# A change to a kernel

A Trainium2 kernel in Tile. Each change is traced through the code before it is run; then its result is given, and at the end why.

## The inputs

From the reference program:

~~~python
D_MODEL = 1024
BATCH = 1
SEQ = 1024
DEPTH = 1
N_MEM = 256
EPS = 1e-6
MLSTM_HEADS = 4
MLSTM_HEAD_DIM = D_MODEL // 4
MLSTM_WIDTH = MLSTM_HEADS * MLSTM_HEAD_DIM
QKV_BLOCK = 4
CONV_WIDTH = 4
CHUNK = 64
ATTN_HEADS = 8
ATTN_HEAD_DIM = D_MODEL // 16
ATTN_WIDTH = ATTN_HEADS * ATTN_HEAD_DIM
ROPE_DIM = ATTN_HEAD_DIM // 4
ROPE_THETA = 500000.0
DILATED_PATTERNS = ((128, 1), (512, 4), (2048, 16))
BAND_BLOCK = 128
XATTN_HEADS = 4
XATTN_HEAD_DIM = D_MODEL // 8
XATTN_WIDTH = XATTN_HEADS * XATTN_HEAD_DIM
MIX_WIDTH = MLSTM_WIDTH + ATTN_WIDTH + XATTN_WIDTH
IN_SIZES = [MLSTM_WIDTH] * 3 + [ATTN_WIDTH] * 4 + [XATTN_WIDTH] * 2
IN_WIDTH = sum(IN_SIZES)
IN_OFFSETS = [int(o) for o in np.cumsum(IN_SIZES)[:-1]]
kernel_name = "hymba_mlstm_dilated_memory_block"
_first_inputs = setup_inputs
_narrow_inputs = setup_inputs
~~~

The reference program's inputs, by name, type and shape:

~~~text
x: float32 [1, 1024, 1024]
mem: float32 [1, 256, 1024]
g_norm: float32 [1, 1024]
w_in: float32 [1, 1024, 6144]
conv_w: float32 [1, 4, 1024]
conv_b: float32 [1, 1024]
w_q_blk: float32 [1, 256, 4, 4]
w_k_blk: float32 [1, 256, 4, 4]
w_v_blk: float32 [1, 256, 4, 4]
w_gate: float32 [1, 3072, 8]
b_gate: float32 [1, 8]
g_head: float32 [1, 1024]
skip: float32 [1, 1024]
g_mem: float32 [1, 1024]
w_mem_kv: float32 [1, 1024, 1024]
w_out: float32 [1, 2048, 1024]
g_final: float32 [1024]
~~~

## The kernel

This version passes the check below.

~~~python
from contextlib import ExitStack
import numpy as np
import concourse.bass as bass
import concourse.tile as tile
from concourse import mybir
from concourse._compat import with_exitstack
F32 = mybir.dt.float32
F32R = mybir.dt.float32r
I32 = mybir.dt.int32
AF = mybir.ActivationFunctionType
ALU = mybir.AluOpType
AX = mybir.AxisListType
P = 128
T = 1024
FILL_AT = [[1, 0, 0, 0], [1, 0, 0, 0], [1, 0, 0, 0], [1, 1, 0, 0]]
FILL_GATE = 2
FILL_HEAD = (1, 2)
KC = 8
EPS = 1e-6
ADD, SUB, MUL, MAX, MIN = ALU.add, ALU.subtract, ALU.mult, ALU.max, ALU.min
@with_exitstack
def hymba_kernel(ctx: ExitStack, tc: tile.TileContext, x, mem, chv, w_all, w_out,
                 wbd, wgt, bgt, g_fin, c_mask, c_cos, c_sin, c_id, c_tri, c_bd,
                 out, dbg=None):
    nc = tc.nc
    V, S, G, PE = nc.vector, nc.scalar, nc.gpsimd, nc.tensor
    base = ctx.enter_context(tc.tile_pool(name="base", bufs=1))
    ps = ctx.enter_context(tc.tile_pool(name="ps", bufs=1, space=bass.MemoryType.PSUM))
    dr = ctx.enter_context(tc.tile_pool(name="dr", bufs=1, space=bass.MemoryType.DRAM))
    def dump(name, ap):
        if dbg is not None and name in dbg:
            nc.sync.dma_start(dbg[name], ap)
    uid = [0]
    def nm(s):
        uid[0] += 1
        return f"{s}_{uid[0]}"
    def pj():
        return ps.tile([P, 512], F32, name=nm("pj"), tag="pj", bufs=2)
    def s1():
        return ps.tile([P, 512], F32, name=nm("s1"), tag="s1", bufs=3)
    def tp():
        return ps.tile([P, 512], F32, name=nm("tp"), tag="tp", bufs=2)
    def po():
        return ps.tile([P, 512], F32, name=nm("po"), tag="po", bufs=1)
    def g4(dt=F32, n=1024):
        return base.tile([P, n], dt, name=nm("g"), tag="g", bufs=NG)
    NG = 14
    def t2k(dt=F32):
        return base.tile([P, 512], dt, name=nm("t2k"), tag="t2k", bufs=6)
    def x4(shape, dt=F32):
        return base.tile(shape, dt, name=nm("x4"), tag="x4", bufs=3)
    def tagged(tag, shape, dt=F32, bufs=1):
        return base.tile(shape, dt, name=nm(tag), tag=tag, bufs=bufs)
    def split(hi, lo, src, eng_lo=None):
        S.activation(hi, src, AF.Copy)
        (eng_lo or V).tensor_tensor(lo, src, hi.bitcast(F32), op=SUB)
    def newton_rsqrt(pool, r, v, shape, tag):
        a = pool.tile(shape, F32, name=nm(tag), tag=tag + "a", bufs=2)
        V.tensor_scalar(r.bitcast(I32), v.bitcast(I32), -0.5, float(0x5F3759DF), op0=MUL, op1=ADD)
        for _ in range(3):
            V.tensor_tensor(a, r, r, op=MUL)
            V.scalar_tensor_tensor(a, a, -0.5, v, op0=MUL, op1=MUL)
            V.scalar_tensor_tensor(r, a, 1.5, r, op0=ADD, op1=MUL)
    ident = base.tile([P, P], F32, name="ident")
    chv_s = base.tile([P, KC, 9], F32, name="chv_s")
    nc.sync.dma_start(ident, c_id)
    nc.sync.dma_start(chv_s, chv)
    G_NORM, G_MEM, CW, CB, G_HEAD, SKIP = 0, 1, 2, 6, 7, 8
    hch = base.tile([P, KC, 7], F32, name="hch")
    V.tensor_scalar(hch, chv_s[:, :, 2:9], 0.5, None, op0=MUL)
    def col(i, j):
        return chv_s[:, j, i:i + 1]
    def hcol(i, j):
        return hch[:, j, i - 2:i - 1]
    def wload(src):
        raw = base.tile([P, 1024], F32, name=nm("wr"), tag="wr", bufs=2)
        nc.sync.dma_start(raw, src)
        hi = base.tile([P, 1024], F32R, name=nm("wh"), tag="wh", bufs=2)
        lo = base.tile([P, 1024], F32R, name=nm("wl"), tag="wl", bufs=2)
        split(hi, lo, raw)
        return hi, lo
    def proj_ch(w, ah, al, c0, n, o):
        hi, lo = w
        cs = slice(c0, c0 + n)
        for k in range(KC):
            ks = slice(k * P, (k + 1) * P)
            PE.matmul(o, hi[:, ks], ah(k, cs), start=k == 0, stop=False)
            PE.matmul(o, hi[:, ks], al(k, cs), start=False, stop=False)
            PE.matmul(o, lo[:, ks], ah(k, cs), start=False, stop=k == KC - 1)
    def proj_t(ws, ah, al, tt, o):
        cs = slice(tt * P, (tt + 1) * P)
        nk = 4 * len(ws)
        for k in range(nk):
            hi, lo = ws[k // 4]
            ks = slice((k % 4) * 256, (k % 4) * 256 + 256)
            PE.matmul(o, ah(k, cs), hi[:, ks], start=k == 0, stop=False)
            PE.matmul(o, ah(k, cs), lo[:, ks], start=False, stop=False)
            PE.matmul(o, al(k, cs), hi[:, ks], start=False, stop=k == nk - 1)
    def h8(dt):
        return base.tile([P, 2, T], dt, name=nm("h8"), tag="hn", bufs=8)
    hnh2 = [h8(F32R) for _ in range(4)]
    hnl2 = [h8(F32R) for _ in range(4)]
    hnh = [hnh2[k // 2][:, k % 2, :] for k in range(KC)]
    hnl = [hnl2[k // 2][:, k % 2, :] for k in range(KC)]
    def hn_h(k, cs):
        return hnh[k][:, cs]
    def hn_l(k, cs):
        return hnl[k][:, cs]
    pa = pm = pk = base
    def load_norm(src, r0, n):
        tiles = []
        for i in range(n):
            xt = g4()
            nc.sync.dma_start(xt, src[(r0 + i) * P:(r0 + i + 1) * P, :])
            ss = base.tile([P, 1], F32, name=nm("ss"), tag="ss", bufs=4)
            rs = base.tile([P, 1], F32, name=nm("rs"), tag="rs", bufs=4)
            junk = pa.tile([P, T], F32, name=nm("junk"), tag="P7", bufs=1)
            S.activation(junk, xt, AF.Square, accum_out=ss)
            V.tensor_scalar(ss, ss, 1.0 / 1024, EPS, op0=MUL, op1=ADD)
            newton_rsqrt(base, rs, ss, [P, 1], "nr")
            V.tensor_scalar(xt, xt, rs, None, op0=MUL)
            tiles.append(xt)
        return tiles
    def xpose_norm(tiles, k, o, scale, oh, ol):
        for i, xt in enumerate(tiles):
            PE.transpose(o[:, i * P:(i + 1) * P], xt[:, k * P:(k + 1) * P], ident)
        n = len(tiles) * P
        S.activation(oh, o[:, :n], AF.Copy, scale=scale)
        V.scalar_tensor_tensor(ol, o[:, :n], scale, oh.bitcast(F32), op0=MUL, op1=SUB)
    def stp(k):
        return (pj, s1, tp, s1, tp, s1)[k % 6]()
    for half in range(2):
        xts = load_norm(x, 4 * half, 4)
        for k in range(KC):
            hs = slice(half * 512, half * 512 + 512)
            xpose_norm(xts, k, stp(k), col(G_NORM, k), hnh[k][:, hs], hnl[k][:, hs])
    dump("hnh0", hnh[0].bitcast(F32))
    def silu2(o, dst):
        th = t2k()
        S.activation(th, o, AF.Tanh, scale=0.5)
        V.scalar_tensor_tensor(dst, th, 1.0, o, op0=ADD, op1=MUL)
    om_d = [[dr.tile([P, 4, 256], F32, name=f"om{h}_{c}", tag=f"om{h}_{c}") for c in range(2)] for h in range(4)]
    zm_d = [[dr.tile([P, 512], F32, name=f"zm{j}_{c}", tag=f"zm{j}_{c}") for c in range(2)] for j in range(8)]
    def fill_om(h):
        ws = [wload(w_all[16 + 2 * h + i]) for i in range(2)]
        for t2 in range(4):
            o = pj()
            for i in range(2):
                proj_t(ws, hn_h, hn_l, 2 * t2 + i, o[:, i * 256:(i + 1) * 256])
            st = t2k()
            S.activation(st, o, AF.Tanh, scale=0.5)
            r = 2 * (t2 % 2)
            nc.sync.dma_start(om_d[h][t2 // 2][:, r:r + 2, :], st.rearrange("p (a b) -> p a b", a=2))
    def fill_zm(j):
        w = wload(w_all[8 + j])
        for c in range(2):
            o = pj()
            proj_ch(w, hn_h, hn_l, c * 512, 512, o)
            st = t2k()
            silu2(o, st)
            nc.sync.dma_start(zm_d[j][c], st)
    fillers = [lambda h=h: fill_om(h) for h in range(4)] + [lambda j=j: fill_zm(j) for j in range(8)]
    fill_at = FILL_AT
    fillers.pop()()
    fillers.pop()()
    NB_IN = 48
    mts = load_norm(mem, 0, 2)
    mh = [g4(F32R) for _ in range(2)]
    ml = [g4(F32R) for _ in range(2)]
    for k in range(KC):
        sl = slice((k % 4) * 256, (k % 4) * 256 + 256)
        xpose_norm(mts, k, stp(k), col(G_MEM, k), mh[k // 4][:, sl], ml[k // 4][:, sl])
    def m_h(k, cs):
        return mh[k // 4][:, (k % 4) * 256 + cs.start:(k % 4) * 256 + cs.stop]
    def m_l(k, cs):
        return ml[k // 4][:, (k % 4) * 256 + cs.start:(k % 4) * 256 + cs.stop]
    kxh, kxl, vxh, vxl = g4(F32R), g4(F32R), g4(F32R), g4(F32R)
    for h in range(4):
        w = wload(w_all[NB_IN + h])
        o = pj()
        proj_ch(w, m_h, m_l, 0, 256, o[:, :256])
        split(kxh[:, h * 256:(h + 1) * 256], kxl[:, h * 256:(h + 1) * 256], o[:, :256])
    for c in range(2):
        ws = [wload(w_all[NB_IN + 4 + 2 * c + i]) for i in range(2)]
        o = pj()
        for kt in range(2):
            proj_t(ws, m_h, m_l, kt, o[:, kt * 256:(kt + 1) * 256])
        v3 = o.rearrange("p (k c) -> p k c", k=2)
        dst = [t.rearrange("p (k c) -> p k c", k=2)[:, :, c * 256:(c + 1) * 256] for t in (vxh, vxl)]
        S.activation(dst[0], v3, AF.Copy)
        V.tensor_tensor(dst[1], v3, dst[0].bitcast(F32), op=SUB)
    y_d = [dr.tile([P, T], F32, name=f"yd{i}", tag=f"yd{i}") for i in range(8)]
    def pt_split(o, n):
        th = pa.tile([P, 512], F32R, name=nm("pth"), tag="pth", bufs=2)
        tl = pa.tile([P, 512], F32R, name=nm("ptl"), tag="ptl", bufs=2)
        split(th[:, :n], tl[:, :n], o[:, :n])
        return th, tl
    XS = 128.0 ** -0.5
    for h in range(4):
        w = wload(w_all[40 + h])
        qh, ql = g4(F32R), g4(F32R)
        for half in range(2):
            o = pj()
            proj_ch(w, hn_h, hn_l, half * 512, 512, o)
            hs = slice(half * 512, half * 512 + 512)
            split(qh[:, hs], ql[:, hs], o)
        w = wload(w_all[44 + h])
        zs = g4()
        for half in range(2):
            o = pj()
            proj_ch(w, hn_h, hn_l, half * 512, 512, o)
            silu2(o, zs[:, half * 512:half * 512 + 512])
        for half in range(2):
            ksl = slice(h * 256, (h + 1) * 256)
            mx = pa.tile([P, 4], F32, name=nm("mx"), tag="mx", bufs=2)
            ls = pa.tile([P, 4], F32, name=nm("ls"), tag="ls", bufs=2)
            pr = g4()
            for i2 in range(2):
                sc = s1()
                for i in range(2):
                    ts = slice((4 * half + 2 * i2 + i) * P, (4 * half + 2 * i2 + i + 1) * P)
                    oi = sc[:, i * 256:(i + 1) * 256]
                    PE.matmul(oi, qh[:, ts], kxh[:, ksl], start=True, stop=False)
                    PE.matmul(oi, qh[:, ts], kxl[:, ksl], start=False, stop=False)
                    PE.matmul(oi, ql[:, ts], kxh[:, ksl], start=False, stop=True)
                m2 = mx[:, 2 * i2:2 * i2 + 2]
                V.tensor_reduce(m2, sc.rearrange("p (a b) -> p a b", a=2), axis=AX.X, op=MAX)
                V.tensor_scalar(m2, m2, -XS, None, op0=MUL)
                for i in range(2):
                    r = 2 * i2 + i
                    S.activation(pr[:, r * 256:(r + 1) * 256], sc[:, i * 256:(i + 1) * 256], AF.Exp,
                                 bias=mx[:, r:r + 1], scale=XS, accum_out=ls[:, r:r + 1])
            V.reciprocal(ls, ls)
            for i in range(4):
                V.tensor_scalar(pr[:, i * 256:(i + 1) * 256], pr[:, i * 256:(i + 1) * 256],
                                ls[:, i:i + 1], 0.5, op0=MUL, op1=MUL)
            ov = po()
            for kt in range(2):
                o = tp()
                for i in range(4):
                    PE.transpose(o[:, i * P:(i + 1) * P],
                                 pr[:, i * 256 + kt * P:i * 256 + (kt + 1) * P], ident)
                th, tl = pt_split(o, 512)
                vs = slice(kt * 512 + h * P, kt * 512 + (h + 1) * P)
                PE.matmul(ov, vxh[:, vs], th, start=kt == 0, stop=False)
                PE.matmul(ov, vxh[:, vs], tl, start=False, stop=False)
                PE.matmul(ov, vxl[:, vs], th, start=False, stop=kt == 1)
            yt = t2k()
            V.tensor_tensor(yt, ov, zs[:, half * 512:half * 512 + 512], op=MUL)
            nc.sync.dma_start(y_d[4 + h][:, half * 512:half * 512 + 512], yt)
    mask, cos_t, sin_t = x4([P, T]), x4([P, T]), x4([P, T])
    nc.sync.dma_start(mask, c_mask)
    nc.sync.dma_start(cos_t, c_cos)
    nc.sync.dma_start(sin_t, c_sin)
    NSW = 2
    sws = [pa.tile([P, 512], F32, name=f"sw{i}", tag=f"sw{i}") for i in range(NSW)]
    for sw in sws:
        G.memset(sw, 0.0)
    nsw = [0]
    def rope(o, half, scale):
        hs = slice(half * 512, half * 512 + 512)
        qf = t2k()
        S.activation(qf, o, AF.Copy, scale=scale)
        sw = sws[nsw[0] % NSW]
        nsw[0] += 1
        for b in (0, 64):
            nc.sync.dma_start(sw[b:b + 8, :], qf[b + 8:b + 16, :])
            nc.sync.dma_start(sw[b + 8:b + 16, :], qf[b:b + 8, :])
        t1 = t2k()
        G.tensor_tensor(t1, sw, sin_t[:, hs], op=MUL)
        G.tensor_tensor(qf, qf, cos_t[:, hs], op=MUL)
        V.tensor_tensor(qf, qf, t1, op=ADD)
        return qf
    v2 = {}
    for pair in range(4):
        if pair % 2 == 0:
            ws = [wload(w_all[32 + 2 * (pair // 2) + i]) for i in range(2)]
            for hd in range(4):
                v2[2 * pair + hd] = g4(F32R).rearrange("p (k c) -> p k c", k=8)
            for t2 in range(4):
                o = pj()
                for i in range(2):
                    proj_t(ws, hn_h, hn_l, 2 * t2 + i, o[:, i * 256:(i + 1) * 256])
                o3 = o.rearrange("p (k c) -> p k c", k=2)
                for hd in range(4):
                    vt = v2[2 * pair + hd][:, 2 * t2:2 * t2 + 2, :]
                    a, b = (0, 64) if hd % 2 == 0 else (64, 0)
                    src = o3[:, :, hd * 64:(hd + 1) * 64]
                    S.activation(vt[:, :, a:a + 64], src, AF.Copy)
                    V.tensor_tensor(vt[:, :, b:b + 64], src, vt[:, :, a:a + 64].bitcast(F32), op=SUB)
        wq = wload(w_all[24 + pair])
        q2 = [g4(F32R), g4(F32R)]
        for half in range(2):
            hs = slice(half * 512, half * 512 + 512)
            o = pj()
            proj_ch(wq, hn_h, hn_l, half * 512, 512, o)
            qf = rope(o, half, 0.125)
            for hd, (a, b) in enumerate(((0, 64), (64, 0))):
                S.activation(q2[hd][a:a + 64, hs], qf[a:a + 64, :], AF.Copy)
                V.tensor_tensor(q2[hd][b:b + 64, hs], qf[a:a + 64, :],
                                q2[hd][a:a + 64, hs].bitcast(F32), op=SUB)
        wk = wload(w_all[28 + pair])
        kh = [g4(F32R), g4(F32R)]
        kl = [g4(F32R), g4(F32R)]
        for half in range(2):
            hs = slice(half * 512, half * 512 + 512)
            o = pj()
            proj_ch(wk, hn_h, hn_l, half * 512, 512, o)
            kf = rope(o, half, 1.0)
            for hd, (a, b) in enumerate(((0, 64), (64, 0))):
                S.activation(kh[hd][a:a + 64, hs], kf[a:a + 64, :], AF.Copy)
                V.tensor_tensor(kl[hd][a:a + 64, hs], kf[a:a + 64, :],
                                kh[hd][a:a + 64, hs].bitcast(F32), op=SUB)
                G.dma_start(kh[hd][b:b + 64, hs], kh[hd][a:a + 64, hs])
                G.dma_start(kl[hd][b:b + 64, hs], kl[hd][a:a + 64, hs])
        wz = wload(w_all[36 + pair])
        zss = []
        for half in range(2):
            o = pj()
            proj_ch(wz, hn_h, hn_l, half * 512, 512, o)
            zs = pa.tile([P, 512], F32, name=nm("zs"), tag="zs", bufs=2)
            silu2(o, zs)
            zss.append(zs)
        for hd in range(2):
            for half in range(2):
                prs = []
                for i in range(4):
                    tt = 4 * half + i
                    n = (tt + 1) * P
                    ts = slice(tt * P, (tt + 1) * P)
                    pr = pa.tile([P, n], F32, name=nm("pr"), tag=f"P{tt}", bufs=1)
                    mp = -1e38
                    for c in range(0, n, 512):
                        c1 = min(n, c + 512)
                        sc = s1()
                        PE.matmul(sc[:, :c1 - c], q2[hd][:, ts], kh[hd][:, c:c1], start=True, stop=False)
                        PE.matmul(sc[:, :c1 - c], q2[hd][:, ts], kl[hd][:, c:c1], start=False, stop=True)
                        mx = pa.tile([P, 1], F32, name=nm("mx"), tag="mx1", bufs=6)
                        m0 = (7 - tt) * P + c
                        V.tensor_tensor_reduce(pr[:, c:c1], sc[:, :c1 - c], mask[:, m0:m0 + c1 - c], 1.0, mp,
                                               op0=ADD, op1=MAX, accum_out=mx)
                        mp = mx
                    V.tensor_scalar(mx, mx, -1.0, None, op0=MUL)
                    ls = pa.tile([P, 1], F32, name=nm("ls"), tag="ls1", bufs=4)
                    S.activation(pr, pr, AF.Exp, bias=mx, accum_out=ls)
                    V.reciprocal(ls, ls)
                    V.tensor_scalar(pr, pr, ls, 0.5, op0=MUL, op1=MUL)
                    prs.append(pr)
                ov = po()
                nkb = 4 * half + 4
                for kb in range(nkb):
                    i0 = max(0, kb - 4 * half)
                    o = tp()
                    for i in range(i0, 4):
                        PE.transpose(o[:, (i - i0) * P:(i - i0 + 1) * P], prs[i][:, kb * P:(kb + 1) * P], ident)
                    n = (4 - i0) * P
                    th, tl = pt_split(o, n)
                    PE.matmul(ov[:, i0 * P:], v2[2 * pair + hd][:, kb, :], th[:, :n], start=kb == 0, stop=False)
                    PE.matmul(ov[:, i0 * P:], v2[2 * pair + hd][:, kb, :], tl[:, :n], start=False,
                              stop=kb == nkb - 1)
                a, b = (0, 64) if hd == 0 else (64, 0)
                tmp = t2k()
                S.activation(tmp[a:a + 64, :], ov[b:b + 64, :], AF.Copy)
                V.tensor_tensor(tmp[a:a + 64, :], ov[a:a + 64, :], tmp[a:a + 64, :], op=ADD)
                V.tensor_tensor(zss[half][a:a + 64, :], tmp[a:a + 64, :], zss[half][a:a + 64, :], op=MUL)
                for _ in range(fill_at[pair][2 * hd + half]):
                    fillers.pop(0)()
        for half in range(2):
            nc.sync.dma_start(y_d[pair][:, half * 512:half * 512 + 512], zss[half])
    bdm = pm.tile([P, 32], F32, name="bdm")
    nc.sync.dma_start(bdm, c_bd)
    wbd_s = pm.tile([P, 4, KC, 4], F32, name="wbd_s")
    nc.sync.dma_start(wbd_s, wbd)
    wgt_s = pm.tile([P, 24, 8], F32, name="wgt_s")
    nc.sync.dma_start(wgt_s, wgt)
    def expand(i, j, dst):
        G.tensor_tensor(dst.rearrange("p (b c) -> p b c", c=4),
                        wbd_s[:, i, j, :].unsqueeze(1).broadcast_to([P, 32, 4]),
                        bdm.unsqueeze(2).broadcast_to([P, 32, 4]), op=MUL)
    wqk_h = g4(F32R).rearrange("p (j c) -> p j c", j=KC)
    wqk_l = g4(F32R).rearrange("p (j c) -> p j c", j=KC)
    wvg3 = x4([P, KC, 136])
    wvg = [wvg3[:, j, :] for j in range(KC)]
    wg2 = g4(F32R).rearrange("p (j c) -> p j c", j=KC)
    wg2z = t2k()[:, :P]
    G.memset(wg2z, 0.0)
    for j in range(KC):
        wT3 = t2k()
        wT = [wT3[:, i * P:(i + 1) * P] for i in range(3)]
        for i in range(3):
            expand(i, j, wT[i])
        expand(3, j, wvg[j][:, :128])
        o = tp()
        PE.matmul(o[:, :128], wT[0], wT[1], start=True, stop=True)
        PE.matmul(o[:, 128:136], wT[0], wgt_s[:, j, :], start=True, stop=False)
        PE.matmul(o[:, 128:136], wT[1], wgt_s[:, 8 + j, :], start=False, stop=True)
        PE.matmul(o[:, 136:144], wT[2], wgt_s[:, 16 + j, :], start=True, stop=True)
        S.activation(wqk_h[:, j, :], o[:, :128], AF.Copy, scale=1.0 / 16)
        V.scalar_tensor_tensor(wqk_l[:, j, :], o[:, :128], 1.0 / 16, wqk_h[:, j, :].bitcast(F32),
                               op0=MUL, op1=SUB)
        V.tensor_copy(wvg[j][:, 128:136], o[:, 136:144])
        V.tensor_copy(wg2[:, j, :], wg2z)
        for c, b in ((0, 0), (4, 64)):
            V.tensor_copy(wg2[:, j, b:b + 4], o[:, 128 + c:132 + c])
            V.tensor_tensor(wg2[:, j, b + 32:b + 36], o[:, 128 + c:132 + c],
                            wg2[:, j, b:b + 4].bitcast(F32), op=SUB)
    v_d = [[dr.tile([P, 4, 256], F32, name=f"vd{h}_{c}", tag=f"vd{h}_{c}") for c in range(2)] for h in range(4)]
    gx = g4().rearrange("p (j c) -> p j c", j=KC)
    G.memset(gx, 0.0)
    gps2 = [s1(), s1()]
    xc = []
    for j in range(KC):
        w = wload(w_all[j])
        xm = x4([P, 1028])
        G.memset(xm[:, 0:4], 0.0)
        xct = g4()
        xc.append(xct)
        for half in range(2):
            o = pj()
            proj_ch(w, hn_h, hn_l, half * 512, 512, o)
            x0 = half * 512
            S.activation(xm[:, 4 + x0:516 + x0], o, AF.Copy)
            cv = t2k()
            V.tensor_scalar(cv, xm[:, 4 + x0:516 + x0], hcol(CW + 3, j), hcol(CB, j), op0=MUL, op1=ADD)
            for i in range(3):
                V.scalar_tensor_tensor(cv, xm[:, 1 + i + x0:513 + i + x0], hcol(CW + i, j), cv, op0=MUL, op1=ADD)
            th = t2k()
            S.activation(th, cv, AF.Tanh)
            V.scalar_tensor_tensor(xct[:, x0:x0 + 512], th, 1.0, cv, op0=ADD, op1=MUL)
            xch, xcl = tagged("pth", [P, 512], F32R, 2), tagged("ptl", [P, 512], F32R, 2)
            split(xch, xcl, xct[:, x0:x0 + 512])
            vst = t2k().rearrange("p (s c) -> p s c", s=4)
            for s0 in (0, 2):
                sg = 4 * half + s0
                o = po()
                for i in range(2):
                    c0 = 4 + (sg + i) * P
                    PE.matmul(o[:, i * 136:(i + 1) * 136], xm[:, c0:c0 + P], wvg[j], start=True, stop=True)
                o3 = o[:, :272].rearrange("p (s c) -> p s c", s=2)
                S.activation(vst[:, s0:s0 + 2, :], o3[:, :, :128], AF.Copy)
                for c, b in ((0, 0), (4, 64)):
                    V.tensor_tensor(gx[:, sg:sg + 2, b:b + 4], o3[:, :, 128 + c:132 + c],
                                    gx[:, sg:sg + 2, b:b + 4], op=ADD)
            nc.sync.dma_start(v_d[j // 2][half][:, :, (j % 2) * P:(j % 2 + 1) * P], vst)
            if j == 7:
                for si in range(4):
                    PE.matmul(gps2[half][:, si * P:(si + 1) * P], gx[:, 4 * half + si, :], ident,
                              start=False, stop=False)
            PE.matmul(gps2[half], wg2[:, j, :], xch, start=j == 0, stop=False)
            PE.matmul(gps2[half], wg2[:, j, :], xcl, start=False, stop=j == 7)
    dump("xc0", xc[0])
    bg = pm.tile([4, 2], F32, name="bg")
    nc.sync.dma_start(bg, bgt)
    one1 = pm.tile([4, 1], F32, name="one1")
    G.memset(one1, 1.0)
    li, ff, t0 = [x4([4, T]) for _ in range(3)]
    t1r = tagged("P7", [4, T])
    mm = g4()[0:4, :]
    for c in range(2):
        hs = slice(c * 512, c * 512 + 512)
        S.activation(li[:, hs], gps2[c][32:36, :], AF.Identity, bias=bg[:, 0:1])
        V.tensor_tensor(li[:, hs], gps2[c][0:4, :], li[:, hs], op=ADD)
        S.activation(ff[:, hs], gps2[c][96:100, :], AF.Identity, bias=bg[:, 1:2])
        V.tensor_tensor(ff[:, hs], gps2[c][64:68, :], ff[:, hs], op=ADD)
    S.activation(t0, ff, AF.Abs)
    S.activation(t0, t0, AF.Exp, scale=-1.0)
    V.tensor_scalar(t1r, t0, 1.0, None, op0=ADD)
    V.scalar_tensor_tensor(t0, t1r, -1.0, t0, op0=ADD, op1=SUB)
    S.activation(t1r, t1r, AF.Ln)
    V.tensor_tensor(t1r, t1r, t0, op=SUB)
    V.scalar_tensor_tensor(ff, ff, 0.0, t1r, op0=MIN, op1=SUB)
    V.tensor_tensor_scan(mm, ff, li, 0.0, op0=ADD, op1=MAX)
    for c in range(2):
        cs = slice(c * 512, c * 512 + 512)
        V.tensor_tensor_scan(t0[:, cs], one1.broadcast_to([4, 512]), ff[:, cs], 0.0, op0=MUL, op1=ADD)
    stk = g4()
    G.memset(stk, 0.0)
    uu = t1r
    V.tensor_tensor(uu, t0, mm, op=SUB)
    V.tensor_tensor(stk[0:4, :], li, t0, op=SUB)
    S.activation(stk[32:36, 0:512], stk[0:4, 0:512], AF.Exp, bias=uu[:, 511:512])
    S.activation(stk[64:68, 512:1024], uu[:, 512:1024], AF.Exp, bias=mm[:, 511:512])
    S.activation(stk[96:100, :], mm, AF.Exp, scale=-1.0)
    u_d = dr.tile([4, T], F32, name="u_d")
    nc.sync.dma_start(u_d, uu)
    dump("mm", mm)
    dump("uu", uu)
    for _ in range(FILL_GATE):
        fillers.pop(0)()
    gcol = pk.tile([P, 8, 4, 4], F32, name="gcol")
    for half in range(2):
        o = tp()
        for i in range(4):
            PE.transpose(o[:, i * P:(i + 1) * P], stk[:, (4 * half + i) * P:(4 * half + i + 1) * P], ident)
        V.tensor_copy(gcol[:, 4 * half:4 * half + 4, :, :],
                      o.rearrange("p (s q c) -> p s q c", s=4, q=4)[:, :, :, 0:4])
    acc = [None] * 4
    def get_acc():
        for i in range(4):
            acc[i] = h8(F32)
            nc.sync.dma_start(acc[i], x[2 * i * P:(2 * i + 2) * P, :].rearrange("(a p) d -> p a d", p=P))
    def final(i):
        ss = base.tile([P, 2], F32, name=nm("fss"), tag="fss", bufs=2)
        rs = base.tile([P, 2], F32, name=nm("frs"), tag="frs", bufs=2)
        for a in range(2):
            junk = g4()
            S.activation(junk, acc[i][:, a, :], AF.Square, accum_out=ss[:, a:a + 1])
        V.tensor_scalar(ss, ss, 1.0 / 1024, EPS, op0=MUL, op1=ADD)
        newton_rsqrt(base, rs, ss, [P, 2], "fnr")
        for a in range(2):
            ot = g4()
            V.scalar_tensor_tensor(ot, acc[i][:, a, :], rs[:, a:a + 1], gf, op0=MUL, op1=MUL)
            nc.sync.dma_start(out[(2 * i + a) * P:(2 * i + a + 1) * P, :], ot)
    def out_group(g, yh, yl):
        if g == 1:
            ws = []
            for nq in range(4):
                raw = base.tile([P, 1024], F32, name=nm("wr"), tag="wr", bufs=2)
                nc.sync.dma_start(raw, w_out[g, nq])
                hi, lo = g4(F32R), g4(F32R)
                split(hi, lo, raw)
                ws.append((hi, lo))
            for t2 in range(4):
                for nq in range(4):
                    o = pj()
                    for i in range(2):
                        proj_t([ws[nq]], yh, yl, 2 * t2 + i, o[:, i * 256:(i + 1) * 256])
                    dst = acc[t2][:, :, nq * 256:(nq + 1) * 256]
                    V.tensor_tensor(dst, o.rearrange("p (a b) -> p a b", a=2), dst, op=ADD)
                final(t2)
            return
        for nq in range(4):
            w = wload(w_out[g, nq])
            for t2 in range(4):
                o = pj()
                for i in range(2):
                    proj_t([w], yh, yl, 2 * t2 + i, o[:, i * 256:(i + 1) * 256])
                dst = acc[t2][:, :, nq * 256:(nq + 1) * 256]
                V.tensor_tensor(dst, o.rearrange("p (a b) -> p a b", a=2), dst, op=ADD)
    def out_split(g, load):
        yh = [h8(F32R) for _ in range(2)]
        yl = [h8(F32R) for _ in range(2)]
        for i in range(4):
            split(yh[i // 2][:, i % 2, :], yl[i // 2][:, i % 2, :], load(i))
        out_group(g, lambda k, cs: yh[k // 2][:, k % 2, cs], lambda k, cs: yl[k // 2][:, k % 2, cs])
    def out_ax(g):
        def load(i):
            raw = base.tile([P, 1024], F32, name=nm("wr"), tag="wr", bufs=2)
            nc.sync.dma_start(raw, y_d[4 * g + i])
            return raw
        out_split(2 + g, load)
    def out_m(g):
        out_split(g, lambda i: xc[4 * g + i])
    def head(h):
        cst = None
        for c in range(2):
            cs = slice(c * 512, c * 512 + 512)
            ub = t2k()
            nc.sync.dma_start(ub, u_d[h:h + 1, cs].broadcast_to([P, 512]))
            ud = t2k().rearrange("p (a b) -> p a b", a=4)
            G.tensor_tensor(ud, ub.rearrange("p (a b) -> p a b", a=4),
                            tri.unsqueeze(1).broadcast_to([P, 4, P]), op=ADD)
            xh, xl = g4(F32R).rearrange("p (d t) -> p d t", d=2), g4(F32R).rearrange("p (d t) -> p d t", d=2)
            qh, ql = g4(F32R).rearrange("p (d t) -> p d t", d=2), g4(F32R).rearrange("p (d t) -> p d t", d=2)
            for d in range(2):
                split(xh[:, d, :], xl[:, d, :], xc[2 * h + d][:, cs])
            for d in range(2):
                o = pj()
                j = 2 * h + d
                PE.matmul(o, wqk_h[:, j, :], xh[:, d, :], start=True, stop=False)
                PE.matmul(o, wqk_h[:, j, :], xl[:, d, :], start=False, stop=False)
                PE.matmul(o, wqk_l[:, j, :], xh[:, d, :], start=False, stop=True)
                split(qh[:, d, :], ql[:, d, :], o)
            vr = x4([P, 4, 256])
            nc.sync.dma_start(vr, v_d[h][c])
            vh = x4([P, 4, 258], F32R)
            vl = x4([P, 4, 258], F32R)
            V.tensor_copy(vh[:, :, 256:258], onz)
            V.tensor_copy(vl[:, :, 256:258], zrz)
            split(vh[:, :, :256], vl[:, :, :256], vr)
            omt = g4().rearrange("p (s c) -> p s c", s=4)
            nc.sync.dma_start(omt, om_d[h][c])
            wts = []
            for s in range(4):
                n = (4 - s) * P
                sg = 4 * c + s
                o = s1()
                for d in range(2):
                    ss = slice(s * P, (s + 1) * P)
                    PE.matmul(o[:, :n], xh[:, d, ss], qh[:, d, s * P:], start=d == 0, stop=False)
                    PE.matmul(o[:, :n], xh[:, d, ss], ql[:, d, s * P:], start=False, stop=False)
                    PE.matmul(o[:, :n], xl[:, d, ss], qh[:, d, s * P:], start=False, stop=d == 1)
                e = t2k()
                bias = gcol[:, sg, 0, h:h + 1]
                S.activation(e[:, :P], ud[:, s, :], AF.Exp, bias=bias)
                if n > P:
                    S.activation(e[:, P:n], ub[:, (s + 1) * P:512], AF.Exp, bias=bias)
                V.tensor_tensor(e[:, :n], o[:, :n], e[:, :n], op=MUL)
                wh = tagged(("pth", "P3", "P1", "P0")[s], [P, n], F32R, 2 if s == 0 else 1)
                wl = tagged(("ptl", "P2", "sw0", "sw1")[s], [P, n], F32R, 2 if s == 0 else 1)
                split(wh, wl, e[:, :n])
                wts.append((wh, wl))
            if c == 0:
                cps = [s1(), s1()]
                for s in range(4):
                    o = tp()
                    for d in range(2):
                        PE.transpose(o[:, d * P:(d + 1) * P], xc[2 * h + d][:, s * P:(s + 1) * P], ident)
                    gs = gcol[:, s, 1, h:h + 1]
                    xg = tagged("P4" if s % 2 == 0 else "P7", [P, 2, 256], F32R)
                    xgh, xgl = xg[:, 0, :], xg[:, 1, :]
                    S.activation(xgh, o[:, :256], AF.Copy, scale=gs)
                    V.scalar_tensor_tensor(xgl, o[:, :256], gs, xgh.bitcast(F32), op0=MUL, op1=SUB)
                    for d in range(2):
                        od = cps[d][:, :258]
                        dsl = slice(d * P, (d + 1) * P)
                        PE.matmul(od, xgh[:, dsl], vh[:, s, :], start=s == 0, stop=False)
                        PE.matmul(od, xgh[:, dsl], vl[:, s, :], start=False, stop=False)
                        PE.matmul(od, xgl[:, dsl], vh[:, s, :], start=False, stop=s == 3)
                ch = tagged("P5", [P, 2, 258], F32R)
                cl = tagged("P6", [P, 2, 258], F32R)
                for d in range(2):
                    split(ch[:, d, :], cl[:, d, :], cps[d][:, :258])
                cst = (ch, cl)
            gt = omt
            dens = pm.tile([P, 4], F32, name=nm("dens"), tag="dens", bufs=2)
            st6 = pm.tile([P, 4, 6], F32, name=nm("st6"), tag="st6", bufs=2)
            mv = pm.tile([P, 4, 2], F32, name=nm("mv"), tag="mv", bufs=2)
            for b in range(4):
                bs = slice(b * P, (b + 1) * P)
                ci = None
                if c == 1:
                    o = tp()
                    for d in range(2):
                        PE.matmul(o[:, :258], qh[:, d, bs], cst[0][:, d, :], start=d == 0, stop=False)
                        PE.matmul(o[:, :258], qh[:, d, bs], cst[1][:, d, :], start=False, stop=False)
                        PE.matmul(o[:, :258], ql[:, d, bs], cst[0][:, d, :], start=False, stop=d == 1)
                    ci = tagged("P4" if b % 2 == 0 else "P7", [P, 258])
                    S.activation(ci, o[:, :258], AF.Copy, scale=gcol[:, 4 + b, 2, h:h + 1])
                o = po()
                for s in range(b + 1):
                    wh, wl = wts[s]
                    w0 = (b - s) * P
                    PE.matmul(o[:, :258], wh[:, w0:w0 + P], vh[:, s, :], start=s == 0, stop=False)
                    PE.matmul(o[:, :258], wh[:, w0:w0 + P], vl[:, s, :], start=False, stop=False)
                    PE.matmul(o[:, :258], wl[:, w0:w0 + P], vh[:, s, :], start=False, stop=s == b)
                num = o
                if ci is not None:
                    V.tensor_tensor(ci, o[:, :258], ci, op=ADD)
                    num = ci
                V.tensor_copy(dens[:, b:b + 1], num[:, 256:257])
                V.scalar_tensor_tensor(gt[:, b, :], omt[:, b, :], 1.0, num[:, :256], op0=ADD, op1=MUL)
                V.bn_stats(st6[:, b, :], gt[:, b, :])
                V.bn_aggr(mv[:, b, :], st6[:, b, :])
            rd = pm.tile([P, 4], F32, name=nm("rd"), tag="rd", bufs=2)
            vv = pm.tile([P, 4], F32, name=nm("vv"), tag="vv", bufs=2)
            rr = pm.tile([P, 4], F32, name=nm("rr"), tag="rr", bufs=2)
            V.scalar_tensor_tensor(rd, dens, -1.0, dens, op0=MUL, op1=MAX)
            V.tensor_tensor(rd, rd, gcol[:, 4 * c:4 * c + 4, 3, h], op=MAX)
            V.reciprocal(rd, rd)
            V.tensor_tensor(vv, rd, rd, op=MUL)
            V.tensor_tensor(vv, vv, mv[:, :, 1], op=MUL)
            V.tensor_scalar(vv, vv, 4.0 * EPS, None, op0=ADD)
            newton_rsqrt(pm, rr, vv, [P, 4], "hr")
            V.tensor_tensor(rr, rr, rd, op=MUL)
            V.scalar_tensor_tensor(vv, mv[:, :, 0], -1.0, rr, op0=MUL, op1=MUL)
            for b in range(4):
                V.tensor_scalar(gt[:, b, :], gt[:, b, :], rr[:, b:b + 1], vv[:, b:b + 1], op0=MUL, op1=ADD)
            for d in range(2):
                j = 2 * h + d
                zt = tagged("zs", [P, 512], F32, 2)
                nc.sync.dma_start(zt, zm_d[j][c])
                sx = t2k()
                S.activation(sx, xc[j][:, cs], AF.Copy, scale=hcol(SKIP, j))
                o = tp()
                for b in range(4):
                    PE.transpose(o[:, b * P:(b + 1) * P], gt[:, b, d * P:(d + 1) * P], ident)
                V.scalar_tensor_tensor(sx, o, hcol(G_HEAD, j), sx, op0=MUL, op1=ADD)
                V.tensor_tensor(xc[j][:, cs], sx, zt, op=MUL)
    tri = pm.tile([P, P], F32, name="tri")
    nc.sync.dma_start(tri, c_tri)
    onz = pm.tile([P, 4, 2], F32, name="onz")
    zrz = pm.tile([P, 4, 2], F32, name="zrz")
    G.memset(zrz, 0.0)
    G.memset(onz, 0.0)
    G.memset(onz[:, :, 0:1], 1.0)
    def fill(n):
        for _ in range(n):
            fillers.pop(0)()
    head(0)
    fill(FILL_HEAD[0])
    head(1)
    fill(FILL_HEAD[1])
    assert not fillers
    head(2)
    get_acc()
    out_ax(0)
    head(3)
    out_ax(1)
    out_m(0)
    gf = g4()
    nc.sync.dma_start(gf, g_fin.broadcast_to([P, T]))
    out_m(1)
def _constants():
    pos = np.arange(T, dtype=np.float32)
    inv = (np.float32(500000.0) ** (-np.arange(0, 16, 2, dtype=np.float32) / np.float32(16))).astype(np.float32)
    ang = (pos[:, None] * inv[None, :]).astype(np.float64)
    cos = np.ones((P, T), np.float32)
    sin = np.zeros((P, T), np.float32)
    for b in (0, 64):
        for i in range(8):
            cos[b + i] = cos[b + 8 + i] = np.cos(ang[:, i])
            sin[b + i] = -np.sin(ang[:, i])
            sin[b + 8 + i] = np.sin(ang[:, i])
    d = np.arange(P)[:, None] + 896 - np.arange(T)[None, :]
    c = ((d >= 0) & (d <= 128)).astype(np.int64) + ((d >= 0) & (d <= 512) & (d % 4 == 0)) + \
        ((d >= 0) & (d % 16 == 0))
    mask = np.where(c > 0, np.log(np.maximum(c, 1)), -1e30).astype(np.float32)
    ident = np.eye(P, dtype=np.float32)
    tri = np.where(np.arange(P)[None, :] >= np.arange(P)[:, None], 0.0, -1e30).astype(np.float32)
    bd = (np.arange(P)[:, None] // 4 == np.arange(32)[None, :]).astype(np.float32)
    return {"c_mask": mask, "c_cos": cos, "c_sin": sin, "c_id": ident, "c_tri": tri, "c_bd": bd}
def _layout(a):
    def ch_block(w, c0):
        return w[:, c0:c0 + 128].reshape(8, 128, 128).transpose(1, 0, 2).reshape(128, 1024)
    def t_block(w, c0, half):
        return w[512 * half:512 * half + 512, c0:c0 + 256].reshape(4, 128, 256).transpose(1, 0, 2).reshape(128, 1024)
    w = a["w_in"][0]
    blocks = [ch_block(w, j * 128) for j in range(8)]
    blocks += [ch_block(w, 1024 + j * 128) for j in range(8)]
    blocks += [t_block(w, 2048 + h * 256, i) for h in range(4) for i in range(2)]
    blocks += [ch_block(w, 3072 + j * 128) for j in range(4)]
    blocks += [ch_block(w, 3584 + j * 128) for j in range(4)]
    blocks += [t_block(w, 4096 + h * 256, i) for h in range(2) for i in range(2)]
    blocks += [ch_block(w, 4608 + j * 128) for j in range(4)]
    blocks += [ch_block(w, 5120 + j * 128) for j in range(4)]
    blocks += [ch_block(w, 5632 + j * 128) for j in range(4)]
    wm = a["w_mem_kv"][0]
    blocks += [ch_block(wm, j * 128) for j in range(4)]
    blocks += [t_block(wm, 512 + h * 256, i) for h in range(2) for i in range(2)]
    w_all = np.stack(blocks)
    wo = a["w_out"][0]
    w_out = wo.reshape(4, 4, 128, 4, 256).transpose(0, 3, 2, 1, 4).reshape(4, 4, 128, 1024)
    def pc(v):
        return v.reshape(8, 128).T
    chv = np.stack([pc(a["g_norm"][0]), pc(a["g_mem"][0])] + [pc(a["conv_w"][0][i]) for i in range(4)] +
                   [pc(a["conv_b"][0]), pc(a["g_head"][0]), pc(a["skip"][0])], axis=2)
    def bd(wb, tr):
        wb = wb.reshape(8, 32, 4, 4)
        if tr:
            wb = wb.transpose(0, 1, 3, 2)
        return wb.reshape(8, 128, 4).transpose(1, 0, 2)
    wbd = np.stack([bd(a["w_q_blk"][0], True), bd(a["w_k_blk"][0], True), bd(a["w_v_blk"][0], True),
                    bd(a["w_v_blk"][0], False)], axis=1)
    wgt = a["w_gate"][0].reshape(24, 128, 8).transpose(1, 0, 2)
    bgt = a["b_gate"][0].reshape(2, 4).T
    return {"x": a["x"][0], "mem": a["mem"][0], "chv": chv, "w_all": w_all, "w_out": w_out, "wbd": wbd,
            "wgt": wgt, "bgt": bgt, "g_fin": a["g_final"].reshape(1, 1024)}
_ORDER = ["x", "mem", "chv", "w_all", "w_out", "wbd", "wgt", "bgt", "g_fin",
          "c_mask", "c_cos", "c_sin", "c_id", "c_tri", "c_bd"]
def kernel(**inputs):
    import concourse.bacc as _bacc
    from concourse.bass_utils import run_bass_kernel_spmd as _run
    host = _layout({k: np.asarray(v) for k, v in inputs.items()})
    host.update(_constants())
    nc = _bacc.Bacc("TRN2", target_bir_lowering=False, num_devices=1)
    arrays, args = {}, []
    for name in _ORDER:
        a = np.ascontiguousarray(host[name])
        arrays[f"in_{name}_dram"] = a
        args.append(nc.dram_tensor(f"in_{name}_dram", a.shape, mybir.dt.from_np(a.dtype),
                                   kind="ExternalInput").ap())
    o = nc.dram_tensor("out_0_dram", (T, 1024), F32, kind="ExternalOutput").ap()
    with tile.TileContext(nc) as tc:
        hymba_kernel(tc, *args, o)
    r = _run(nc, [arrays], core_ids=[0])
    return r.results[0]["out_0_dram"].reshape(1, T, 1024)
~~~

## The check

Each version is built for the chip and then run in the instruction-level simulator with its race detector on. The run must end, and the outputs must be finite and agree with the reference within bounds. A version can fail by a data race, a semaphore race, a deadlock, NaN or inf, wrong values, a read of memory that it has not written, or a refusal by the build. The simulator fills memory that was never written with NaN and refuses most reads of bytes that still belong to an earlier tile. Tile gives a tile its slot at its first write; tiles of one tag take their slots in the order in which the code first writes them, while other ready work may be reordered; a deadlock over slots is found when the kernel is built.

## Change 1, to the kernel above

~~~diff
--- before.py
+++ after.py
@@ -12,9 +12,9 @@
 AX = mybir.AxisListType
 P = 128
 T = 1024
-FILL_AT = [[1, 0, 0, 0], [1, 0, 0, 0], [1, 0, 0, 0], [1, 1, 0, 0]]
+FILL_AT = [[1, 0, 0, 0], [1, 0, 0, 0], [1, 0, 0, 0], [1, 0, 0, 0]]
 FILL_GATE = 2
-FILL_HEAD = (1, 2)
+FILL_HEAD = (2, 2, 0)
 KC = 8
 EPS = 1e-6
 ADD, SUB, MUL, MAX, MIN = ALU.add, ALU.subtract, ALU.mult, ALU.max, ALU.min
@@ -45,8 +45,9 @@
     def g4(dt=F32, n=1024):
         return base.tile([P, n], dt, name=nm("g"), tag="g", bufs=NG)
     NG = 14
+    NT2K = 4
     def t2k(dt=F32):
-        return base.tile([P, 512], dt, name=nm("t2k"), tag="t2k", bufs=6)
+        return base.tile([P, 512], dt, name=nm("t2k"), tag="t2k", bufs=NT2K)
     def x4(shape, dt=F32):
         return base.tile(shape, dt, name=nm("x4"), tag="x4", bufs=3)
     def tagged(tag, shape, dt=F32, bufs=1):
@@ -147,7 +148,7 @@
             o = pj()
             for i in range(2):
                 proj_t(ws, hn_h, hn_l, 2 * t2 + i, o[:, i * 256:(i + 1) * 256])
-            st = t2k()
+            st = tagged("st", [P, 512], F32, 2)
             S.activation(st, o, AF.Tanh, scale=0.5)
             r = 2 * (t2 % 2)
             nc.sync.dma_start(om_d[h][t2 // 2][:, r:r + 2, :], st.rearrange("p (a b) -> p a b", a=2))
@@ -156,10 +157,14 @@
         for c in range(2):
             o = pj()
             proj_ch(w, hn_h, hn_l, c * 512, 512, o)
-            st = t2k()
-            silu2(o, st)
+            st = tagged("st", [P, 512], F32, 2)
+            S.activation(st, o, AF.Tanh, scale=0.5)
+            V.scalar_tensor_tensor(st, st, 1.0, o, op0=ADD, op1=MUL)
             nc.sync.dma_start(zm_d[j][c], st)
-    fillers = [lambda h=h: fill_om(h) for h in range(4)] + [lambda j=j: fill_zm(j) for j in range(8)]
+    fillers = []
+    for h in range(4):
+        fillers.append(lambda h=h: fill_om(h))
+        fillers += [lambda j=j: fill_zm(j) for j in (2 * h, 2 * h + 1)]
     fill_at = FILL_AT
     fillers.pop()()
     fillers.pop()()
@@ -404,7 +409,15 @@
             V.tensor_copy(wg2[:, j, b:b + 4], o[:, 128 + c:132 + c])
             V.tensor_tensor(wg2[:, j, b + 32:b + 36], o[:, 128 + c:132 + c],
                             wg2[:, j, b:b + 4].bitcast(F32), op=SUB)
-    v_d = [[dr.tile([P, 4, 256], F32, name=f"vd{h}_{c}", tag=f"vd{h}_{c}") for c in range(2)] for h in range(4)]
+    tri = pm.tile([P, P], F32, name="tri")
+    nc.sync.dma_start(tri, c_tri)
+    onz = pm.tile([P, 4, 2], F32, name="onz")
+    zrz = pm.tile([P, 4, 2], F32, name="zrz")
+    G.memset(zrz, 0.0)
+    G.memset(onz, 0.0)
+    G.memset(onz[:, :, 0:1], 1.0)
+    v_d = [[[dr.tile([P, 4, 258], F32, name=f"vd{h}_{c}_{i}", tag=f"vd{h}_{c}_{i}") for i in range(2)]
+            for c in range(2)] for h in range(4)]
     gx = g4().rearrange("p (j c) -> p j c", j=KC)
     G.memset(gx, 0.0)
     gps2 = [s1(), s1()]
@@ -429,7 +442,7 @@
             V.scalar_tensor_tensor(xct[:, x0:x0 + 512], th, 1.0, cv, op0=ADD, op1=MUL)
             xch, xcl = tagged("pth", [P, 512], F32R, 2), tagged("ptl", [P, 512], F32R, 2)
             split(xch, xcl, xct[:, x0:x0 + 512])
-            vst = t2k().rearrange("p (s c) -> p s c", s=4)
+            vst = [t2k(F32R).rearrange("p (s c) -> p s c", s=4) for _ in range(2)]
             for s0 in (0, 2):
                 sg = 4 * half + s0
                 o = po()
@@ -437,11 +450,15 @@
                     c0 = 4 + (sg + i) * P
                     PE.matmul(o[:, i * 136:(i + 1) * 136], xm[:, c0:c0 + P], wvg[j], start=True, stop=True)
                 o3 = o[:, :272].rearrange("p (s c) -> p s c", s=2)
-                S.activation(vst[:, s0:s0 + 2, :], o3[:, :, :128], AF.Copy)
+                split(vst[0][:, s0:s0 + 2, :], vst[1][:, s0:s0 + 2, :], o3[:, :, :128])
                 for c, b in ((0, 0), (4, 64)):
                     V.tensor_tensor(gx[:, sg:sg + 2, b:b + 4], o3[:, :, 128 + c:132 + c],
                                     gx[:, sg:sg + 2, b:b + 4], op=ADD)
-            nc.sync.dma_start(v_d[j // 2][half][:, :, (j % 2) * P:(j % 2 + 1) * P], vst)
+            for i in range(2):
+                vdt = v_d[j // 2][half][i]
+                nc.sync.dma_start(vdt[:, :, (j % 2) * P:(j % 2 + 1) * P], vst[i].bitcast(F32))
+                if j % 2 == 0:
+                    nc.sync.dma_start(vdt[:, :, 256:258], (onz, zrz)[i])
             if j == 7:
                 for si in range(4):
                     PE.matmul(gps2[half][:, si * P:(si + 1) * P], gx[:, 4 * half + si, :], ident,
@@ -571,13 +588,9 @@
                 PE.matmul(o, wqk_h[:, j, :], xl[:, d, :], start=False, stop=False)
                 PE.matmul(o, wqk_l[:, j, :], xh[:, d, :], start=False, stop=True)
                 split(qh[:, d, :], ql[:, d, :], o)
-            vr = x4([P, 4, 256])
-            nc.sync.dma_start(vr, v_d[h][c])
-            vh = x4([P, 4, 258], F32R)
-            vl = x4([P, 4, 258], F32R)
-            V.tensor_copy(vh[:, :, 256:258], onz)
-            V.tensor_copy(vl[:, :, 256:258], zrz)
-            split(vh[:, :, :256], vl[:, :, :256], vr)
+            vh, vl = x4([P, 4, 258], F32R), x4([P, 4, 258], F32R)
+            G.dma_start(vh, v_d[h][c][0])
+            G.dma_start(vl, v_d[h][c][1])
             omt = g4().rearrange("p (s c) -> p s c", s=4)
             nc.sync.dma_start(omt, om_d[h][c])
             wts = []
@@ -657,12 +670,10 @@
             rr = pm.tile([P, 4], F32, name=nm("rr"), tag="rr", bufs=2)
             V.scalar_tensor_tensor(rd, dens, -1.0, dens, op0=MUL, op1=MAX)
             V.tensor_tensor(rd, rd, gcol[:, 4 * c:4 * c + 4, 3, h], op=MAX)
-            V.reciprocal(rd, rd)
+            V.tensor_scalar(rd, rd, 1e15, 2.0 * EPS ** 0.5, op0=MIN, op1=MUL)
             V.tensor_tensor(vv, rd, rd, op=MUL)
-            V.tensor_tensor(vv, vv, mv[:, :, 1], op=MUL)
-            V.tensor_scalar(vv, vv, 4.0 * EPS, None, op0=ADD)
+            V.tensor_tensor(vv, vv, mv[:, :, 1], op=ADD)
             newton_rsqrt(pm, rr, vv, [P, 4], "hr")
-            V.tensor_tensor(rr, rr, rd, op=MUL)
             V.scalar_tensor_tensor(vv, mv[:, :, 0], -1.0, rr, op0=MUL, op1=MUL)
             for b in range(4):
                 V.tensor_scalar(gt[:, b, :], gt[:, b, :], rr[:, b:b + 1], vv[:, b:b + 1], op0=MUL, op1=ADD)
@@ -677,13 +688,6 @@
                     PE.transpose(o[:, b * P:(b + 1) * P], gt[:, b, d * P:(d + 1) * P], ident)
                 V.scalar_tensor_tensor(sx, o, hcol(G_HEAD, j), sx, op0=MUL, op1=ADD)
                 V.tensor_tensor(xc[j][:, cs], sx, zt, op=MUL)
-    tri = pm.tile([P, P], F32, name="tri")
-    nc.sync.dma_start(tri, c_tri)
-    onz = pm.tile([P, 4, 2], F32, name="onz")
-    zrz = pm.tile([P, 4, 2], F32, name="zrz")
-    G.memset(zrz, 0.0)
-    G.memset(onz, 0.0)
-    G.memset(onz[:, :, 0:1], 1.0)
     def fill(n):
         for _ in range(n):
             fillers.pop(0)()
@@ -691,8 +695,9 @@
     fill(FILL_HEAD[0])
     head(1)
     fill(FILL_HEAD[1])
+    head(2)
+    fill(FILL_HEAD[2])
     assert not fillers
-    head(2)
     get_acc()
     out_ax(0)
     head(3)
~~~

### Trace

1. The diff, hunk by hunk.
 - `FILL_AT` loses one entry in pair 3; `FILL_HEAD` becomes `(2, 2, 0)`.
 - Tag `t2k` goes from 6 slots to 4.
 - `fill_om` and `fill_zm` take `st` from a new tag `st`, 2 slots of 2 KiB; `fill_zm` works in place.
 - `fillers` is interleaved per head.
 - `tri`, `onz` and `zrz` are built earlier.
 - `v_d` becomes two DRAM tiles `[P, 4, 258]` per (h, c).
 - `vst` becomes a hi/lo pair in F32R; the constant columns go to DRAM.
 - `head` loads `vh`, `vl` by `G.dma_start`; tile `vr` and five instructions go.
 - The normalisation after `dens` is rewritten.
 - `fill(FILL_HEAD[2])` follows `head(2)`.

2. Are all fillers run, and each before its reader? The list is om0, zm0, zm1, om1, zm2, zm3, om2, zm4, zm5, om3, zm6, zm7. Two `fillers.pop()()` calls run zm7 and zm6. Ten remain. `FILL_AT` sums to 4 (om0, zm0, zm1, om1), `FILL_GATE` takes zm2, zm3, then `head(0)` reads om0, zm0, zm1. `fill(2)` runs om2, zm4; `head(1)` reads om1, zm2, zm3. `fill(2)` runs zm5, om3; `head(2)` reads om2, zm4, zm5. `fill(0)` leaves an empty list, so the assert holds, and `head(3)` finds om3, zm6, zm7. The lambdas bind `h=h` and `j=j`, and the iterable `(2 * h, 2 * h + 1)` is evaluated at once. `hn` is overwritten only by `get_acc()`, after the last filler. Every DRAM tile has a writer first.

3. Space: tag `t2k` gives back 2 × 2048 = 4096 bytes and tag `st` takes 2 × 2048 = 4096 bytes. The three moved tiles are the same tiles in `base`. `x4` keeps its largest shape, 8 × 136 × 4 = 4352 bytes, above 4 × 258 × 4 = 4128. The SBUF sum does not change.

4. Can four `t2k` slots starve?
 - `rope` holds `qf` and `t1`, then `tmp` or a `th` in `silu2`: two or three at once.
 - In the weight loop `wg2z` holds one slot through j = 7 and `wT3` takes one per trip.
 - In the conv loop, one half writes `cv`, `th`, `vst[0]`, `vst[1]`, exactly four. `cv` and `th` end at the write of `xct`, which depends on neither `vst`. The next half's `cv` takes a freed slot; its `vst` pair may have to wait for the old pair's stores to finish, and those wait on `split`. At j = 0 the wait for `wg2z` and the last `wT3` concerns earlier work only.
 - In `head`, `ub` and `ud` stay through the s loop, leaving two slots for `e`, each released by its `split`. The two `sx` come after.
 At each of these places the tiles that must live together fit in four slots, so no cycle forms.

5. `st` in `fill_zm`: `S.activation(st, o, AF.Tanh, scale=0.5)` then `V.scalar_tensor_tensor(st, st, 1.0, o, ...)`. Equal addresses, one PSUM input, the same formula as `silu2`. Both are tracked accesses of one tile. Closed.

6. The v split. `split(vst[0][:, s0:s0 + 2, :], vst[1][...], o3[:, :, :128])` has ScalarE read the `po` bank and write hi, then VectorE compute `src - hi` with one PSUM input. Could the two engines collide on the bank? The subtract reads hi, so it follows the activation, and the `gx` adds are on VectorE too. `s0` = 0 writes rows 0..1 and `s0` = 2 rows 2..3, so all 512 columns of each `vst` are written before its store. The store uses `.bitcast(F32)` into an F32 DRAM tile on sync: no cast, so HWDGE is legal for it.

7. Is all of each `v_d` tile written before it is read? For j = 2h the columns 0..127 and 256..257 are stored; for j = 2h+1, columns 128..255. First trip j = 0, half 0: `v_d[0][0][0]` gets hi and `onz`, `v_d[0][0][1]` gets lo and `zrz`. A middle trip, j = 5, half 1: `v_d[2][1]`, columns 128..255; its constants came at j = 4. Last, j = 7, half 1: `v_d[3][1]` is completed. The sources `onz` and `zrz` are `[P, 4, 2]`, matching `vdt[:, :, 256:258]`, and their memsets now stand above the loop, with 1.0 put in column 0 after the zero fill. So `vh` gets (1, 0) and `vl` gets (0, 0), as the deleted copies gave.

8. `G.dma_start(vh, v_d[h][c][0])`: F32 source, F32R destination. The Trainium skill, on DMA, says that a float32r destination always casts and that a cast needs the GpSimd queue. This one is issued there. Values were already rounded when ScalarE or VectorE wrote them as F32R, and 0 and 1 are exact, so the cast changes no product of the old form. The Trainium skill also says that DMAs through one engine are not ordered; these reads follow sync-queue stores. `v_d` comes from the pool `dr`, so its writes and reads are tracked tile accesses, and a semaphore wait goes between them.

9. Slots of `x4` in `head`: two tiles per c against three slots. At (0, 0) `li`, `ff`, `t0` must have ended; their last readers are the scans, `uu` and `stk`, all earlier. At (0, 1), `vh` takes the free slot and `vl` waits for the matmuls of (0, 0). Could the wait block the GpSimd queue against those matmuls? They need the `ud` and the `vh` and `vl` loads of (0, 0), issued on GpSimd before, and nothing later from it. No hang follows.

10. Normalisation. Old: d = 1/D, rr = d / sqrt(d²·var + 4 EPS). New: rd = min(D, 1e15) · 2·sqrt(EPS), vv = rd² + var, rr = 1/sqrt(var + 4·EPS·D²). Multiplying numerator and denominator by D shows the equality. The shift `-mean * rr` reads the final `rr` in both. Overflow: 1e15 × 0.002 = 2e12, squared 4e24, within fp32; Newton then has r near 5e-13 and r² near 2.5e-25, still normal. Underflow: D is at least exp(-m), which sits near 1 for moderate gates, so vv stays around 1e-6 or above. Where D exceeds 1e15 both forms give a value near zero.

11. Operands of step 10: `tensor_scalar` with two immediates and MIN, MUL; `MIN` is bound at the top. `vv` is read by `newton_rsqrt` before it is overwritten. `tri`, `onz` and `zrz` keep their function-scope names, so `head` finds `tri`. No PSUM is involved.

12. Weighing. No step ended in a fault. The riskiest new access is the casting load of `vh`/`vl` from DRAM pieces stored by several sync DMAs; full column coverage (step 7) and `G.dma_start(vh, v_d[h][c][0])` on tracked tiles close it. The remaining doubt lies in four `t2k` slots and in numeric extremes of D. The forecast is a pass.

Verdict before the run: it passes the check (chance of passing: 88 in 100).

### Result

The version passed the check.

## Why change 1 passed

A near version produced NaN or inf:

~~~text
NonfiniteError: zm1_0_351 has 65536 nan elements, 100%
~~~

From that version to this one:

~~~diff
--- before.py
+++ after.py
@@ -13,7 +13,7 @@
 P = 128
 T = 1024
-FILL_AT = [[1, 0, 0, 0], [1, 0, 0, 0], [0, 0, 0, 0], [1, 0, 0, 0]]
+FILL_AT = [[1, 0, 0, 0], [1, 0, 0, 0], [1, 0, 0, 0], [1, 0, 0, 0]]
 FILL_GATE = 2
-FILL_HEAD = (2, 2, 1)
+FILL_HEAD = (2, 2, 0)
 KC = 8
 EPS = 1e-6
@@ -162,5 +162,8 @@
             V.scalar_tensor_tensor(st, st, 1.0, o, op0=ADD, op1=MUL)
             nc.sync.dma_start(zm_d[j][c], st)
-    fillers = [lambda h=h: fill_om(h) for h in range(4)] + [lambda j=j: fill_zm(j) for j in range(8)]
+    fillers = []
+    for h in range(4):
+        fillers.append(lambda h=h: fill_om(h))
+        fillers += [lambda j=j: fill_zm(j) for j in (2 * h, 2 * h + 1)]
     fill_at = FILL_AT
     fillers.pop()()
~~~

The place most easily broken is the filler schedule. `head(h)` loads `om_d[h][c]` and, through `zm_d[j][c]`, `zm_d` for j = 2h and 2h+1; each must be filled by a call earlier in the code. By the check, unwritten memory holds NaN; and Tile, which takes dependencies from the accesses traced so far, orders a read only after writes already traced.

In the near version the list is om0 to om3, then zm0 to zm7, and two `fillers.pop()()` take zm7 and zm6. `FILL_AT` sums to 3 (om0, om1, om2) and `FILL_GATE = 2` takes om3 and zm0. `head(0)` then reads zm1, which `fill(2)` writes only afterwards. The message fits: `zm1_0` is all NaN, 65536 = 128 × 512 elements. All 10 remaining fillers still run, so `assert not fillers` cannot see it.

Here `FILL_AT` sums to 4 and the interleaved list gives om0, zm0, zm1, om1, zm2, zm3 before `head(0)`; om2, zm4 follow it, and zm5, om3 follow `head(1)`. Each head's three fillers precede it. By count, not run, either differing hunk alone would put zm1 before `head(0)`. The kernel before the change kept the grouped list but ran 5 + 2 fillers, reaching zm2.

On a chip. No chip run of this version is shown, and a pass in the simulator leaves that open.

The trace in hindsight. Step 2 decided it: it ran the list filler by filler and matched each head's reads, where the near version fails; step 12 nevertheless named the `vh`/`vl` load as riskiest. One false statement, in step 2: "`hn` is overwritten only by `get_acc()`". Tag `hn` has 8 slots; `get_acc` takes 4 and the `h8(F32R)` tiles of `out_split` take the others. Those too come after the last filler, so the closure stands. Step 10's "near 1 for moderate gates" is a guess about the inputs; the pass does not show D itself, only that the outputs stay in bounds for the tested inputs. It does settle the build's doubt over four `t2k` slots.

To carry over. When deferred producers are reordered or their per-site counts changed, list what has run before each consumer and compare it with that consumer's reads; an empty-list assert checks the total, not the order.
